# A change to a kernel

A Trainium2 kernel in raw Bass. Each change is traced through the code before it is run; then its result is given, and at the end why.

## The inputs

From the reference program:

~~~python
D_MODEL = 1024
BATCH = 1
SEQ = 256
DEPTH = 1
CHUNK = 64
PLE_DIM = 256
BRANCH_WIDTH = D_MODEL // 2
N_BRANCH = 4
SG_BLOCK = 128
SG_GROUPS = 4
SG_WIDTH = BRANCH_WIDTH
GLA_HEADS = 4
GLA_DK = 64
GLA_DV = BRANCH_WIDTH // GLA_HEADS
GLA_RANK = 16
GLA_TAU = 16.0
ATT_HEADS = 8
ATT_HD = BRANCH_WIDTH // ATT_HEADS
ATT_BAND = 9
MAX_REL = 256
REL_TABLE = CHUNK + MAX_REL
CONV_WIDTH = BRANCH_WIDTH
CONV_K = 31
D_FF = 4 * D_MODEL
EPS = 1e-6
NEG_INF = -1e30
IN_SPLITS = (SG_WIDTH, SG_WIDTH,
             GLA_HEADS * GLA_DK, GLA_HEADS * GLA_DK, GLA_HEADS * GLA_DV, GLA_HEADS * GLA_DV, GLA_RANK,
             ATT_HEADS * ATT_HD, ATT_HEADS * ATT_HD, ATT_HEADS * ATT_HD,
             CONV_WIDTH, CONV_WIDTH)
IN_COLS = 2 * SG_WIDTH + 2 * GLA_HEADS * GLA_DK + 2 * GLA_HEADS * GLA_DV + GLA_RANK + 3 * ATT_HEADS * ATT_HD + 2 * CONV_WIDTH
M_HEADS = 4
M_HEAD_DIM = 128
M_WIDTH = M_HEADS * M_HEAD_DIM
M_CONV = 4
M_CHUNK = 64
A_HEADS = 8
A_HEAD_DIM = 64
N_MOD = 6
def setup_inputs(seed=0):
    out = dict(first_inputs(seed))
    for name, value in second_inputs(seed + 1).items():
        if name != "x":
            out[name + "_2"] = value
    return out
def setup_inputs(seed=0):
    import zlib
    import numpy as np
    out = dict(_drawn_inputs(seed))
    spreads = {}
    factors = {'sg_ln_g': 4.262,
     'sg_ln_b': 8.0,
     'gla_b_a': 4.42,
     'gla_norm_g': 3.788,
     'conv_dw_b': 4.11,
     'conv_ln_g': 3.356,
     'conv_ln_b': 8.0,
     'b_gate': 8.0,
     'norm3_g': 8.0,
     'b_ple_gate': 8.0,
     'ada_b_2': 2.75,
     'norm1_g_2': 8.0,
     'norm2_g_2': 8.0,
     'normf_g_2': 26.611,
     'conv_b_2': 175.21,
     'm_norm_g_2': 31.552}
    for name, (base, spread) in spreads.items():
        noise = np.random.default_rng([zlib.crc32(name.encode()), seed]).standard_normal(out[name].shape)
        drawn = base * np.exp(spread * noise) if base else spread * noise
        out[name] = jnp.asarray(drawn.astype(out[name].dtype))
    for name, factor in factors.items():
        out[name] = (out[name] * factor).astype(out[name].dtype)
    return out
~~~

## The kernel

This version passes the check below. Parts that the changes do not touch are left out, as marked.

~~~python
from contextlib import ExitStack
import numpy as np
import concourse.bass as bass
from concourse import mybir
F32 = mybir.dt.float32
F32R = mybir.dt.float32r
I32 = mybir.dt.int32
ALU = mybir.AluOpType
ACT = mybir.ActivationFunctionType
AXX = mybir.AxisListType.X
D = 1024
T = 256
KD = 8
# ... lines 14 to 16 left out
EPS = 1e-6
# ... lines 18 to 88 left out
    off, at = {}, 0
# ... lines 90 to 119 left out
def slab_ends():
    out, u = {}, 0
    for name, (kind, w, lead, c0, m, K) in zip(NAMES, plan()):
# ... lines 123 to 127 left out
        else:
            u += m // 128 * K
# ... lines 130 to 135 stand in the diff
    "sg": ([14, 14], [8, 11, 12, 15, 16, 22, 24, 25, 26], [9, 23, 24]),
    "gla": ([19, 25, 28, 30, 32, 32, 34, 39], [20, 22, 24, 27, 29, 31, 36, 38, 41, 43],
            [20, 21, 22, 25, 33, 34, 37, 39, 42]),
    "att": ([n for h in range(4) for n in (44 + 6 * h, 48 + 6 * h, 50 + 6 * h)],
            [n for h in range(4) for n in (45 + 6 * h, 47 + 6 * h, 51 + 6 * h)],
# ... lines 141 to 151 stand in the diff
    "rope": [186, 188, 190, 192],
    "att2": [n for h in range(4) for n in (196 + 5 * h, 197 + 5 * h, 199 + 5 * h)] + [215],
# ... lines 154 to 159 left out
    def up(self, *name, by=1):
        self.n += by
        for each in (name if isinstance(name[0], tuple) else (name,)):
            self.value[each] = self.n
        return self.h, by
    def at(self, *name):
        return self.h, self.value[name] if self.fixed else 0
# ... lines 167 to 171 left out
    def wait_ge(self, h, value):
        if self.seen.get(h.name, 0) < value:
            self.seen[h.name] = value
            self.engine.wait_ge(h, value)
# ... lines 176 to 180 left out
def build(nc, A, out):
    ctx = ExitStack()
    COFF, NCOL = columns()
    PLAN = dict(zip(NAMES, plan()))
# ... lines 185 to 187 left out
    for name, after in STEPS.items():
        for of, each in zip(steps, after if isinstance(after, tuple) else (after,) * 3):
# ... lines 190 to 195 stand in the diff
        every = []
        def signals(names):
            of = [Signal(ctx.enter_context(nc.semaphore(name))) for name in names.split()]
            every.extend(of)
            return of
# ... lines 201 to 203 left out
        cols = sb("cols", [128, NCOL])
        mats = sb("mats", [128, NMAT])
        ones = sb("ones", [128, 128])
        cosT = sb("cosT", [128, T])
        sinT = sb("sinT", [128, T])
        H = sb("H", [128, KD, T])
        Ahi = sb("Ahi", [128, KD, T], F32R)
        Alo = sb("Alo", [128, KD, T], F32R)
        mod = sb("mod", [128, 48])
        modg = sb("modg", [128, 24])
        shb = sb("shb", [128, 8])
        t512 = [sb(f"t512_{i}", [128, 512]) for i in range(2)]
        nrm = sb("nrm", [128, 5 * T])
        acc, aw, std = nrm[:, 0:T], nrm[:, T:2 * T], nrm[:, 2 * T:3 * T]
        rbc, rbc2 = nrm[:, 3 * T:4 * T], nrm[:, 4 * T:5 * T]
        hv = [t512[i][:, j * T:(j + 1) * T] for i in range(2) for j in range(2)]
        banks = [ctx.enter_context(nc.psum_tensor(f"bank{i}", [128, 512], F32)) for i in range(8)]
        p1 = ExitStack()
        s1 = lambda name, shape, dt=F32: sb(name, shape, dt, p1)
        TB = s1("TB", [128, 8, 384])
        bc1 = s1("bc1", [128, 1792])
        sgw = s1("sgw", [128, 4, 128])
        wa2 = s1("wa2", [16, 256])
        gates = s1("gates", [128, 8, T])
        merged = s1("merged", [128, 8, T])
        u_t = merged[:, 0:4, :]
# ... lines 230 to 235 stand in the diff
        gq = s1("gq", [128, 2, T])
        gr = s1("gr", [128, 4, T])
        aT = nrm[:, 0:T]
        la = s1("la", [128, 2, 256])
        lb = s1("lb", [128, 2, 256])
        aq = s1("aq", [128, 4, T])
        ak = s1("ak", [128, 4, T])
        av = s1("av", [128, 2, 512])
# ... lines 244 to 250 stand in the diff
        P1 = s1("P1", [128, 2, 384])
        stat2 = s1("stat2", [128, 16])
        p1.close()
        p2 = ExitStack()
# ... lines 255 to 271 stand in the diff
        s3 = lambda name, shape, dt=F32: sb(name, shape, dt, p3)
# ... lines 273 to 279 left out
        ifg = s3("ifg", [128, T])
# ... lines 281 to 311 left out
        ident = mat("I")
        pairv = lambda b: b[:, :].rearrange("p (j t) -> p j t", j=2)
        flat = lambda t, p: t[:, 2 * p:2 * p + 2, :].rearrange("p a t -> p (a t)")
        half = lambda j: slice(j * T, (j + 1) * T)
# ... lines 316 to 320 left out
        x_in = signals("x0 x1 x2 x3")
        ar_in = signals("ar0 ar1 ar2")
        g1_in, cols_in, mats_in, bc1_in, sgw_in, wa2_in, tb_in, pos_in, pT_in, bc2_in, stored = signals(
            "g1 cols_l mats_l bc1_l sgw_l wa2_l tb_l pos_l pT_l bc2_l stored")
        hi, lo_v, mm, drained_s, drained_v = signals("hi lo_v mm drained_s drained_v")
        sq, added, summed, root, rstd = signals("sq added summed root rstd")
        ones_v, pad_g, sgm_g, tbm_g, mpad_g = signals("ones_v pad_g sgm_g tbm_g mpad_g")
        xh_s, xh_v = signals("xh_s xh_v")
        xa_m, xa_s, xa_v = signals("xa_m xa_s xa_v")
        xb_m, xb_s, xb_v = signals("xb_m xb_s xb_v")
# ... lines 331 to 334 left out
        emb_s, emb_v, emb_m = signals("emb_s emb_v emb_m")
        conv_v, conv_s, conv_pe = signals("conv_v conv_s conv_pe")
        sg_v, sg_s, sg_pe = signals("sg_v sg_s sg_pe")
        gla_v, gla_s, gla_pe = signals("gla_v gla_s gla_pe")
        att_v, att_s, att_pe = signals("att_v att_s att_pe")
# ... lines 340 to 346 stand in the diff
        ml_v, ml_s, ml_pe, rope_v, rope_pe = signals("ml_v ml_s ml_pe rope_v rope_pe")
        mo_s, gab_s, merge2_v, merge2_s = signals("mo_s gab_s merge2_v merge2_s")
        zg_v, zg_s, fg_s, out_v = signals("zg_v zg_s fg_s out_v")
# ... lines 350 to 356 left out
        def sync_program(sp):
            w = Waiting(sp)
            def load_slab(s):
                if s >= NRAW:
                    w.wait_ge(*hi.at(s - NRAW))
                    w.wait_ge(*low(s - NRAW))
                sp.dma_start(raw[:, s % NRAW, :], A["stream"][s]).then_inc(*raw_in[s % NRAW].up(s, by=16))
            def fetch(n):
# ... lines 365 to 371 stand in the diff
                fetch(1)
                for n in range(48):
                    fetch(n + 2)
                    yield
            tasks = {"ada": ada()}
            def load_x(p):
                sp.dma_start(H[:, 2 * p:2 * p + 2, :], A["xT"][:, 2 * p:2 * p + 2, :]).then_inc(*x_in[p].up("in", by=16))
            load_x(0)
# ... lines 380 to 385 stand in the diff
            load_slab(2)
            sp.dma_start(cols[:, 8:NCOL], A["cols"][:, 8:NCOL]).then_inc(*cols_in.up("in", by=16))
            load_slab(3)
            load_slab(4)
            sp.dma_start(mats[:, :], A["mats"]).then_inc(*mats_in.up("in", by=16))
            for s in range(5, 7):
                load_slab(s)
            for name in NAMES:
                if name == "gq":
                    sp.dma_start(TB[:, :, :], A["TB"]).then_inc(*tb_in.up("in", by=16))
                if name == "ff1":
                    w.wait_ge(*mm.at("wo", 3))
                    sp.dma_start(posi, A["pos"]).then_inc(*pos_in.up("in", by=16))
# ... lines 399 to 405 stand in the diff
                        continue
# ... lines 407 to 413 stand in the diff
                        sp.dma_start(bc1[:, :], A["bc1"]).then_inc(*bc1_in.up("in", by=16))
                        sp.dma_start(sgw[:, :, :], A["sgw"]).then_inc(*sgw_in.up("in", by=16))
                        sp.dma_start(wa2[:, :], A["wa2"]).then_inc(*wa2_in.up("in", by=16))
            for p in range(4):
                w.wait_ge(*out_v.at(p))
                sp.dma_start(out[:, 2 * p:2 * p + 2, :], H[:, 2 * p:2 * p + 2, :]).then_inc(*stored.up(p, by=16))
            w.wait_ge(*stored.at(3))
        def tensor_program(pe):
            w = Waiting(pe)
            def total(tag, b):
                w.wait_ge(*ones_v.at("set"))
                w.wait_ge(*added.at(tag, 3))
                pe.matmul(banks[b][:, 0:T], ones[:, :], acc, start=True, stop=True).then_inc(*summed.up(tag))
            def r1():
                w.wait_ge(*ones_v.at("set"))
                w.wait_ge(*added.at("r1", 3))
                for tt in range(2):
                    for j in range(2):
                        i = pe.matmul(banks[5][:, tt:tt + 1], t512[0][:, j * T + tt * 128:j * T + tt * 128 + 128],
                                      ones[:, 0:1], start=j == 0, stop=j == 1)
                i.then_inc(*summed.up("r1c"))
                for j in range(2):
                    i = pe.matmul(banks[3][:, 0:T], ones[:, :], t512[0][:, half(j)], start=j == 0, stop=j == 1)
                i.then_inc(*summed.up("r1"))
                yield
            def conv():
                w.wait_ge(*att_v.at("lo", 3))
                for ct in range(4):
                    w.wait_ge(*conv_v.at("tap", 30, ct))
                    i = pe.matmul(banks[3][:, 0:T], ones[:, :], cv[:, ct, :], start=ct == 0, stop=ct == 3)
                i.then_inc(*conv_pe.up("mean"))
                yield
                w.wait_ge(*conv_s.at("sq"))
                for ct in range(4):
                    i = pe.matmul(banks[3][:, 0:T], ones[:, :], ypad[:, ct, 0:T], start=ct == 0, stop=ct == 3)
                i.then_inc(*conv_pe.up("var"))
# ... lines 450 to 515 left out
            def att():
                for hp in range(4):
# ... lines 518 to 531 left out
                    for hf in range(2):
                        b, sp = banks[6 + hf], pbuf[hf][0]
# ... lines 534 to 541 left out
                    if hp:
                        w.wait_ge(*att_v.at("lo", hp - 1))
                    for hf in range(2):
                        h, pt = 2 * hp + hf, pbuf[hf][1]
                        o = banks[3][64 * hf:64 * hf + 64, 0:T]
                        w.wait_ge(*att_s.at("p", hp, hf))
                        pe.matmul(o, av[:, 0, h * 64:(h + 1) * 64], pt[:, 0:256], start=True, stop=False,
                                  skip_group_check=True)
# ... lines 550 to 571 stand in the diff
                for tt in range(2):
                    i = pe.transpose(banks[3][:, tt * 128:tt * 128 + 128], ifg[:, tt * 128:(tt + 1) * 128], ident)
                i.then_inc(*ifg_pe.up("t"))
                for _ in range(4):
# ... lines 576 to 581 left out
            def mlstm():
# ... lines 583 to 626 left out
            def rope():
                for p in range(4):
                    b = banks[5 + p % 2]
                    w.wait_ge(*drained("aqk", p))
                    if p >= 2:
                        w.wait_ge(*rope_v.at("m", p - 2))
                    for j in range(2):
                        i = pe.matmul(b[:, j * T:(j + 1) * T], mat("RT"), a8[:, 2 * p + j, :], start=True, stop=True)
                    i.then_inc(*rope_pe.up(p))
                    yield
            def att2():
                for hp in range(4):
# ... lines 639 to 652 left out
                    for hf in range(2):
                        b, sp = banks[5 + hf], pbuf2[hf][0]
# ... lines 655 to 662 left out
                    else:
                        w.wait_ge(*root.at("A"))
                    for hf in range(2):
# ... lines 666 to 668 left out
                        pe.matmul(o, av2[:, 0, h * 64:(h + 1) * 64], pt[:, 0:256], start=True, stop=False,
# ... lines 670 to 677 stand in the diff
                    w.wait_ge(*xh_v.at(k))
                    return Yhi[1 + k // 4][:, k % 4, :], Ylo[1 + k // 4][:, k % 4, :]
                if name == "br0":
                    w.wait_ge(*sg_s.at("hi", k // 2))
                    w.wait_ge(*sg_v.at("lo", k // 2))
                    return Yhi[0][:, k, :], Ylo[0][:, k, :]
                if name == "br1":
                    w.wait_ge(*gla_s.at("hi", k))
# ... lines 686 to 798 left out
            for name in NAMES[1:]:
                kind, _, _, _, m, K = PLAN[name]
                if kind == "T":
                    bs = [bank(name, tt) for tt in range(2)]
                    for k in range(K):
                        xh, xl = ready(name, k)
                        wh, wl = weights(m // 128)
                        for tt in range(2):
# ... lines 807 to 811 left out
                            if of:
                                i.then_inc(*mm.up(*of))
# ... lines 814 to 817 left out
                for p in range(-(-m // 2)):
                    nt = min(2, m - 2 * p)
                    b = bank(name, p)
# ... lines 821 to 827 stand in the diff
                        os = [b[:, half(j)] for j in range(2)]
                    for k in range(K):
                        xh, xl = ready(name, k)
                        for j in range(nt):
# ... lines 832 to 839 left out
                            if of:
                                i.then_inc(*mm.up(*of))
                            if u % SLAB == 0 and not last:
# ... lines 843 to 850 stand in the diff
                if name == "ple":
                    total("r3", 3)
                if name == "dn":
                    total("r5", 3)
        def vector_program(v):
# ... lines 856 to 866 left out
            def add_squares(tag, p, t):
                w.wait_ge(*sq.at(tag, p))
                if p:
                    w.wait_ge(*added.at(tag, p - 1))
                    v.tensor_tensor(acc, acc, t[:, 0:T], ALU.add).then_inc(*added.up(tag, p, 0))
                    w.wait_ge(*added.at(tag, p, 0))
                    v.tensor_tensor(acc, acc, t[:, T:2 * T], ALU.add).then_inc(*added.up((tag, p)))
                else:
                    v.tensor_tensor(acc, t[:, 0:T], t[:, T:2 * T], ALU.add).then_inc(*added.up((tag, p)))
            def reciprocal(tag, dst):
                w.wait_ge(*root.at(tag))
                v.reciprocal(dst, std).then_inc(*rstd.up(tag))
# ... lines 879 to 907 left out
            def r1():
                w.wait_ge(*root.at("r1c"))
                v.reciprocal(stat[:, 10:12], stat[:, 8:10]).then_inc(*rstd.up("r1c"))
                reciprocal("r1", rbc)
                yield
            def xa():
                w.wait_ge(*rstd.at("r1"))
                yield from split_x(lambda k: col("n1g", k), rbc, xa_m, xa_s, xa_v,
                                   lambda k: Ahi[:, k, :], lambda k: Alo[:, k, :])
# ... lines 917 to 925 left out
                            v.tensor_scalar(o, y, c, col("cb", ct), ALU.mult, ALU.add).then_inc(*conv_v.up("tap", j, ct))
# ... lines 927 to 973 left out
                        v.tensor_tensor(ov, bv, bias, ALU.add).then_inc(*sg_v.up("add", gp, n))
# ... lines 975 to 1069 left out
            def att():
                w.wait_ge(*tbm_g.at("set"))
                for hp in range(4):
                    scores(hp, 4, pbuf, stat2, lambda h: TB[:, h, :], att_v, att_s, att_pe)
                    yield
                    weigh(hp, pbuf, stat2, att_v, att_s)
                    yield
                    w.wait_ge(*att_s.at("hi", hp))
                    v.tensor_tensor(Ylo[1][:, hp, :], banks[3][:, 0:T], Yhi[1][:, hp, :].bitcast(F32), ALU.subtract
                                    ).then_inc(*att_v.up("lo", hp))
                    yield
            def att2():
                for hp in range(4):
                    scores(hp, 5, pbuf2, stat3, lambda h: mat("CM", 384), att2_v, att2_s, att2_pe)
                    yield
                    weigh(hp, pbuf2, stat3, att2_v, att2_s)
                    yield
                    yield
                    w.wait_ge(*att2_s.at("hi", hp))
                    v.tensor_tensor(Yalo[:, hp, :], t512[1 - hp % 2][:, 0:T], Yahi[:, hp, :].bitcast(F32),
                                    ALU.subtract).then_inc(*att2_v.up("lo", hp))
            def trig():
# ... lines 1092 to 1099 left out
                for dst, shift in ((sinT, 0.0), (cosT, hp)):
# ... lines 1101 to 1117 left out
                    w.wait_ge(*trig_v.at("top", shift))
                    v.tensor_scalar(o, o, -3.1415925, None, ALU.max).then_inc(*trig_v.up("angle", shift))
# ... lines 1120 to 1143 stand in the diff
                for i, (sc, gn) in enumerate(((8, "m1g"), (32, "m2g"))):
                    o = modg[:, 8 * i:8 * i + 8]
# ... lines 1146 to 1157 stand in the diff
            def x4():
# ... lines 1159 to 1167 stand in the diff
                                           op0=ALU.mult, op1=ALU.mult).then_inc(*res_v.up("fin", k))
                    if k % 2:
                        yield
            def mconv():
                w.wait_ge(*mpad_g.at("set"))
# ... lines 1173 to 1296 left out
            def rope():
                for p in range(4):
# ... lines 1299 to 1312 left out
                    if p < 2:
# ... lines 1314 to 1321 stand in the diff
                                              in1=hi_[:, k, 0:T].bitcast(F32), op0=ALU.mult, op1=ALU.subtract)
            def gain(tag, p, of):
                w.wait_ge(*(drained_v if tag == "wo" else res_v).at(tag, p))
# ... lines 1325 to 1327 left out
            def ahead(tag, p, g, hi_, lo_):
                w.wait_ge(*(drained_v if tag == "wo2" else res_v).at(tag, p))
                for k in (2 * p, 2 * p + 1):
                    w.wait_ge(*ah_s.at(tag, k))
                    scaled_low(k, g(k), hi_, lo_).then_inc(*ah_v.up((tag, k)))
            def shift(tag, src, hi_, lo_):
                for c in (T, T + 1):
                    w.wait_ge(*shift_s.at(tag, c))
# ... lines 1336 to 1355 stand in the diff
                if name == "br0":
# ... lines 1357 to 1407 left out
            def after_pair(name, p, b):
# ... lines 1409 to 1431 left out
                elif name == "ff2":
# ... lines 1433 to 1441 left out
                    add_squares("r3", p, t512[0])
                elif name == "pg":
                    t = araw[:, p % 3, 0:512]
                    w.wait_ge(*mm.at(name, p))
                    w.wait_ge(*rstd.at("r3"))
# ... lines 1447 to 1460 stand in the diff
                elif name == "mv":
                    w.wait_ge(*mm.at(name, p))
                    w.wait_ge(*bc2_in.at("in"))
                    v.tensor_tensor(mv[:, p, :], b[:, :], bc2[:, :], ALU.add).then_inc(*drained_v.up((name, p)))
                elif name == "pa":
                    w.wait_ge(*mm.at(name, p))
# ... lines 1467 to 1501 left out
            def after(name):
                if name == "ff1":
                    w.wait_ge(*emb_s.at("hi"))
# ... lines 1505 to 1520 stand in the diff
                    fin_b(1)
                if name == "pm":
                    shift("wo2", mod[:, 24:32], hi0, lo0)
# ... lines 1524 to 1552 left out
            v.tensor_tensor(t512[0][:, :], t512[0][:, :], t512[1][:, :], ALU.add).then_inc(*added.up("r1", 1))
            w.wait_ge(*sq.at("r1", 3))
            v.tensor_tensor(scr[:, 0:512], scr[:, 0:512], scr[:, 512:1024], ALU.add).then_inc(*added.up("r1", 2))
            w.wait_ge(*added.at("r1", 2))
            v.tensor_tensor(t512[0][:, :], t512[0][:, :], scr[:, 0:512], ALU.add).then_inc(*added.up("r1", 3))
# ... lines 1558 to 1570 left out
        def scalar_program(a):
# ... lines 1572 to 1581 left out
            def square(tag, p, t):
                a.activation(t, H[:, 2 * p:2 * p + 2, :], ACT.Square).then_inc(*sq.up((tag, p)))
# ... lines 1584 to 1612 left out
            def xa():
                yield from split_x(xa_m, xa_s, lambda k: Ahi[:, k, :])
# ... lines 1615 to 1690 left out
            def att():
                for hp in range(4):
                    exps(hp, pbuf, stat2, att_v, att_s)
                    yield
                    turned(hp, 6, pbuf, att_s, att_pe)
                    yield
                    w.wait_ge(*att_pe.at("o", hp, 1))
                    a.activation(Yhi[1][:, hp, :], banks[3][:, 0:T], ACT.Copy).then_inc(*att_s.up("hi", hp))
                    yield
            def att2():
                for hp in range(4):
# ... lines 1702 to 1707 left out
                    if hp >= 2:
                        w.wait_ge(*att2_v.at("lo", hp - 2))
                    w.wait_ge(*att2_pe.at("o", hp, 1))
                    a.activation(t, banks[7][:, 0:T], ACT.Identity, bias=col("bav", hp)).then_inc(*att2_s.up("o", hp))
                    w.wait_ge(*att2_s.at("o", hp))
# ... lines 1713 to 1736 stand in the diff
            def mconv():
                for p in range(4):
                    yield
                    yield
                    w.wait_ge(*mqk_v.at(p, 3, 1))
                    m = mqk[:, 2 * p:2 * p + 2, :]
                    a.activation(m, m, ACT.Silu).then_inc(*mqk_s.up(p))
                    yield
            def ifg_task():
                w.wait_ge(*ifg_v.at("ift"))
                a.activation(lf[:, :, :], ift[:, :, 4:8], ACT.Abs).then_inc(*ifg_s.up("abs"))
                yield
                w.wait_ge(*ifg_s.at("abs"))
                a.activation(lf[:, :, :], lf[:, :, :], ACT.Exp, scale=-1.0).then_inc(*ifg_s.up("exp"))
                yield
                w.wait_ge(*ifg_s.at("exp"))
                a.activation(lf[:, :, :], lf[:, :, :], ACT.Ln, bias=1.0).then_inc(*ifg_s.up("ln"))
                yield
            def mlstm():
                for hp in range(2):
# ... lines 1757 to 1775 left out
                    for i in range(2):
                        w.wait_ge(*ml_pe.at("n", hp, i))
                        a.activation(hsc[:, i, 0, :], banks[3 + i][:, 0:T], ACT.Sqrt, scale=1.0 / 128, bias=col("eps")
                                     ).then_inc(*ml_s.up("root", hp, i))
                    yield
                    for i in range(2):
                        h = 2 * hp + i
                        w.wait_ge(*ml_v.at("y", h))
# ... lines 1784 to 1790 stand in the diff
                for k in (2 * p, 2 * p + 1):
                    a.activation(Ahi[:, k, :], H[:, k, :], ACT.Copy, scale=col(of, k)).then_inc(*ga_s.up((tag, k)))
            def ahead(tag, p, g, hi_):
                w.wait_ge(*(drained_v if tag == "wo2" else res_v).at(tag, p))
                w.wait_ge(*mod_v.at("gg"))
                for k in (2 * p, 2 * p + 1):
                    a.activation(hi_[:, k, 0:T], H[:, k, :], ACT.Copy, scale=g(k)).then_inc(*ah_s.up((tag, k)))
# ... lines 1798 to 1813 left out
            def after_pair(name, p, b):
# ... lines 1815 to 1863 left out
                elif name == "ple":
                    w.wait_ge(*emb_v.at("lo"))
                    copied(name, p, b[:, :], ple[:, pair, :], ACT.Copy)
                elif name == "pg":
                    t = araw[:, p % 3, 0:512]
                    w.wait_ge(*drained_v.at(name, p))
                    for j in range(2):
# ... lines 1871 to 1879 stand in the diff
                    a.activation(std, banks[6][:, 0:T], ACT.Sqrt, scale=1.0 / D, bias=col("eps2")
                                 ).then_inc(*aw_s.up("root"))
                elif name == "mq1":
                    w.wait_ge(*mm.at(name, p))
# ... lines 1884 to 1926 left out
            def after(name):
# ... lines 1928 to 1959 left out
                if name == "zu0":
# ... lines 1961 to 1967 left out
                    a.activation(flat(Uhi, 0), sg_[:, 0, :], ACT.Copy).then_inc(*xu_s.up(0))
                if name == "dn":
                    square_root("r5", 3)
            def first_high(k):
                w.wait_ge(*x_in[k // 2].at("in"))
# ... lines 1973 to 1979 stand in the diff
                c = slice(q * 512, q * 512 + 512)
                w.wait_ge(*first_in[q].at("in"))
                a.activation(whi[:, 0, c], raw[:, 0, c], ACT.Copy).then_inc(*hi.up(("half", q), (q - 1,)))
# ... lines 1983 to 2001 left out
        def gpsimd_program(g):
            w = Waiting(g)
            g.memset(ypad[:, :, 0:30], 0.0).then_inc(*pad_g.up("set"))
            w.wait_ge(*pad_g.at("set"))
            w.wait_ge(*sgw_in.at("in"))
            g.memset(sgw[64:128, :, 0:64], 0.0).then_inc(*sgm_g.up("set"))
            w.wait_ge(*sgm_g.at("set"))
            w.wait_ge(*tb_in.at("in"))
            g.memset(TB[0:64, :, 64:128], NEG).then_inc(*tbm_g.up("first"))
            w.wait_ge(*tbm_g.at("first"))
# ... lines 2012 to 2018 stand in the diff
        for program, _ in programs:
# ... lines 2020 to 2081 left out
    half = 32
# ... lines 2083 to 2127 left out
    A = {n: nc.dram_tensor("in_" + n, a.shape, mybir.dt.from_np(a.dtype), kind="ExternalInput").ap()
         for n, a in arrays.items()}
# ... lines 2130 to 2134 left out
~~~

## The check

Each version is built for the chip and then run in the instruction-level simulator with its race detector on. The run must end, and the outputs must be finite and agree with the reference within bounds. A version can fail by a data race, a semaphore race, a deadlock, NaN or inf, wrong values, a read of memory that it has not written, or a refusal by the build. The simulator fills memory that was never written with NaN and refuses most reads of bytes that still belong to an earlier tile.

## Change 1, to the kernel above

~~~diff
--- before.py
+++ after.py
@@ -130,6 +130,8 @@
             if u % SLAB == 0:
                 out[name, 0] = out[name, 1] = u // SLAB - 1
     return out
+ADA = [66, 68, 70, 72, 74, 77, 79, 81] + [97 + i * 13 // 10 for i in range(40)]
+SUMS = [ADA[8 * b + 7] + 1 for b in range(6)]
 STEPS = {
     "r1": ([3], [4], [3, 5]),
     "xa": ([], [5, 6, 7, 8, 9], [5, 6, 7, 8]),
@@ -141,11 +143,13 @@
             [n for h in range(4) for n in (45 + 6 * h, 48 + 6 * h, 50 + 6 * h)]),
     "conv": ([73, 77], [*(n for n in range(18, 72) if n not in (36, 41, 63, 64)), 75, 79, 80, 81, 82, 83],
              [73, 75, 77, 79, 80, 81, 82]),
-    "trig": [98, 100, 102, 104, 106, 108],
-    "ada": [97 + b + b // 4 for b in range(48)] + [157, 158, 159, 160, 160.5, 161, 161.5],
-    "r2": [98, 99, 100],
+    "trig": ([], [98, 100, 102, 104, 106, 108], [104, 110]),
+    "ada": ([], ADA, [58]),
+    "sums": (SUMS, [n + 1 for n in SUMS] + [SUMS[5] + 3], []),
+    "r2": ([98], [96, 100, 101], [98]),
     "xb": [172, 173, 174, 174],
-    "final": [179, 182, 185, 188, 191],
+    "A": ([181], [177, 178, 180, 184], [175, 178, 179, 182]),
+    "final": ([], [185, 187, 189, 191], []),
     "mconv": [*range(175, 187)],
     "ifg": [181, 182, 183, 184, 186],
     "mlstm": [186, 187, 189, 192, 193, 194, 200, 201, 202, 204, 207, 208, 209, 209],
@@ -190,6 +194,9 @@
             for n in each:
                 of.setdefault(n, []).append(name)
     pe_steps, v_steps, s_steps = steps
+    sp_steps = {}
+    for n in ADA:
+        sp_steps.setdefault(n, []).append("ada")
     with ctx:
         def sb(name, shape, dt=F32, c=ctx):
             return c.enter_context(nc.sbuf_tensor(name, shape, dt))
@@ -230,6 +237,7 @@
         vt = merged[:, 4:8, :].rearrange("p (a b) t -> p a (b t)", a=2)
         Yhi = [s1(f"Yhi{i}", [128, 4, T], F32R) for i in range(3)]
         Ylo = [s1(f"Ylo{i}", [128, 4, T], F32R) for i in range(3)]
+        St = s1("St", [128, 4, 2, 128])
         Zhi, Zlo = (Yhi[1], Yhi[2]), (Ylo[1], Ylo[2])
         gk = s1("gk", [128, 2, 256])
         gv = s1("gv", [128, 2, 512])
@@ -244,7 +252,6 @@
         ypad = s1("ypad", [128, 4, 30 + T])
         cv = s1("cv", [128, 4, T])
         cg = s1("cg", [128, 4, T])
-        St = s1("St", [128, 4, 2, 128])
         dec = s1("dec", [128, 2, 4])
         stat = s1("stat", [128, 16])
         scr = s1("scr", [128, 1024])
@@ -255,17 +262,19 @@
         s2 = lambda name, shape, dt=F32: sb(name, shape, dt, p2)
         Fhi = s2("Fhi", [128, 32, T], F32R)
         Flo = s2("Flo", [128, 32, T], F32R)
-        aacc = s2("aacc", [128, 6 * D])
+        Bhi = s2("Bhi", [128, 2, T], F32R)
         araw = s2("araw", [128, 3, 1024])
-        csil = s2("csil", [128, 8])
-        Bhi = s2("Bhi", [128, 2, T], F32R)
+        aacc0 = s2("aacc0", [128, 1024])
+        aacc1 = s2("aacc1", [128, 1024])
         Blo = s2("Blo", [128, 2, T], F32R)
         ple = s2("ple", [128, 8, T])
         ftmp = s2("ftmp", [128, 512])
         p2.close()
         posi, ki = ple[:, 0, :].bitcast(I32), ple[:, 1, :].bitcast(I32)
         ang, kf, pT = ple[:, 2, :], ple[:, 3, :], ple[:, 4:6, :]
-        g2 = modg[:, 16:24]
+        g2, csil = modg[:, 16:24], shb
+        aacc = (aacc0, aacc1)
+        aw2 = nrm[:, 0:2 * T]
         xb_ = Fhi[:, :, :].rearrange("p a t -> p (a t)")[:, 0:16 * (T + 2)].rearrange("p (h k t) -> p h k t", h=2, k=8)
         hib, lob = xb_[:, 0], xb_[:, 1]
         p3 = ExitStack()
@@ -340,7 +349,7 @@
         att2_v, att2_s, att2_pe = signals("att2_v att2_s att2_pe")
         gate_s, merge_v, merge_s = signals("gate_s merge_v merge_s")
         res_v, trig_v, trig_s = signals("res_v trig_v trig_s")
-        ada_v, ada_s, ada_pe, mod_v = signals("ada_v ada_s ada_pe mod_v")
+        ada_v, ada_s, ada_pe, red_v, mod_v, mod_s = signals("ada_v ada_s ada_pe red_v mod_v mod_s")
         r2_v, aw_v, aw_pe, aw_s, rb_v = signals("r2_v aw_v aw_pe aw_s rb_v")
         shift_s, shift_v, mqk_v, mqk_s = signals("shift_s shift_v mqk_v mqk_s")
         fin_v, fin_s, ifg_v, ifg_s, ifg_pe = signals("fin_v fin_s ifg_v ifg_s ifg_pe")
@@ -365,7 +374,11 @@
                 if n < 48:
                     if n >= 3:
                         w.wait_ge(*ada_v.at(n - 3))
-                    sp.dma_start(araw[:, n % 3, :], A["ada"][n // 6, :, (n % 6) * 1024:(n % 6) * 1024 + 1024]
+                    else:
+                        w.wait_ge(*gla_s.at("hi", 3))
+                        w.wait_ge(*gla_v.at("lo", 3))
+                        w.wait_ge(*gla_pe.at("o", 1))
+                    sp.dma_start(araw[:, n % 3, :], A["ada"][n % 8, :, (n // 8) * 1024:(n // 8) * 1024 + 1024]
                                  ).then_inc(*ar_in[n % 3].up(n, by=16))
             def ada():
                 fetch(0)
@@ -380,6 +393,8 @@
             for q in range(2):
                 c = slice(q * 512, q * 512 + 512)
                 sp.dma_start(raw[:, 0, c], A["stream"][0][:, c]).then_inc(*first_in[q].up("in", by=16))
+                if q == 0:
+                    load_x(1)
             load_slab(1)
             load_x(2)
             load_x(3)
@@ -399,7 +414,7 @@
                     sp.dma_start(pT, A["pT"]).then_inc(*pT_in.up("in", by=16))
                 if name == "mq0":
                     w.wait_ge(*mm.at("pg", 3))
-                    w.wait_ge(*added.at("A", 3))
+                    w.wait_ge(*aw_v.at(3))
                     sp.dma_start(bc2[:, :], A["bc2"]).then_inc(*bc2_in.up("in", by=16))
                 for what, n in EVENTS[name]:
                     if what == "pair":
@@ -407,7 +422,7 @@
                     for s in ((7, 8) if n == 1 else (n + 7,)):
                         if n >= 1 and n == int(n) and s < NS:
                             load_slab(int(s))
-                    for task in v_steps.get(n, ()):
+                    for task in sp_steps.get(n, ()):
                         if task in tasks:
                             next(tasks[task], None)
                     if n == 7:
@@ -550,22 +565,27 @@
                         pe.matmul(o[:, 128:256], av[:, 1, h * 64:(h + 1) * 64], pt[:, 256:384], start=False,
                                   stop=True, skip_group_check=True).then_inc(*att_pe.up("o", hp, hf))
                     yield
-            def ada():
-                for _ in range(48):
-                    yield
-                for g in range(12):
-                    b = banks[4 + g % 4]
-                    w.wait_ge(*ada_v.at(42 + g // 2))
-                    if g >= 4:
-                        w.wait_ge(*ada_v.at("red", g - 4))
-                    for j in range(4):
-                        c = (4 * g + j) * 128
-                        i = pe.transpose(b[:, j * 128:(j + 1) * 128], aacc[:, c:c + 128], ident)
-                    i.then_inc(*ada_pe.up(g))
-                    if g % 2:
-                        yield
+            def sums():
+                for cb in range(6):
+                    w.wait_ge(*mats_in.at("in"))
+                    w.wait_ge(*ada_v.at(8 * cb + 7))
+                    if cb:
+                        w.wait_ge(*red_v.at(cb - 1))
+                    else:
+                        w.wait_ge(*att_s.at("p", 3, 1))
+                    for j in range(8):
+                        i = pe.transpose(banks[6 + j // 4][:, j % 4 * 128:j % 4 * 128 + 128],
+                                         aacc[cb % 2][:, j * 128:j * 128 + 128], ident)
+                    i.then_inc(*ada_pe.up(cb))
+                    yield
             def r2():
                 total("r2", 3)
+                yield
+            def normed():
+                w.wait_ge(*added.at("A", 3))
+                for j in range(2):
+                    i = pe.matmul(banks[7][:, 0:T], ones[:, :], t512[0][:, half(j)], start=j == 0, stop=j == 1)
+                i.then_inc(*summed.up("A"))
                 yield
             def ifg_task():
                 w.wait_ge(*drained("mif", 0))
@@ -670,8 +690,8 @@
                                   skip_group_check=True)
                         pe.matmul(o[:, 128:256], av2[:, 1, h * 64:(h + 1) * 64], pt[:, 256:384], start=False,
                                   stop=True, skip_group_check=True).then_inc(*att2_pe.up("o", hp, hf))
-            tasks = {"r1": r1(), "conv": conv(), "sg": sg(), "gla": gla(), "att": att(), "ada": ada(), "r2": r2(),
-                     "ifg": ifg_task(), "mlstm": mlstm(), "rope": rope(), "att2": att2()}
+            tasks = {"r1": r1(), "conv": conv(), "sg": sg(), "gla": gla(), "att": att(), "sums": sums(), "r2": r2(),
+                     "A": normed(), "ifg": ifg_task(), "mlstm": mlstm(), "rope": rope(), "att2": att2()}
             def ready(name, k):
                 if name in UNNORMED:
                     w.wait_ge(*xh_s.at(k))
@@ -821,7 +841,7 @@
                     if wide:
                         second = 5 if (name, p) in (("mq0", 1), ("zu0", 0)) else 4
                         os = [b[:, 0:T + 2], banks[second][:, 0:T + 2]]
-                        w.wait_ge(*(ada_v.at("red", 11) if name == "mq0" else ml_s.at("root", 1, 1)))
+                        w.wait_ge(*(red_v.at(5) if name == "mq0" else ml_s.at("root", 1, 1)))
                         if name == "zu0":
                             w.wait_ge(*att2_s.at("p", 3, 0))
                     else:
@@ -843,8 +863,9 @@
                                 tick()
                     if (name, p) == ("mq0", 0):
                         w.wait_ge(*aw_v.at(3))
-                        pe.matmul(banks[6][:, 0:T], ones[:, :], aw, start=True, stop=True).then_inc(*aw_pe.up("aw"))
-                        total("A", 7)
+                        for j in range(2):
+                            i = pe.matmul(banks[6][:, 0:T], ones[:, :], aw2[:, half(j)], start=j == 0, stop=j == 1)
+                        i.then_inc(*aw_pe.up("aw"))
                     if (name, p) == ("zg0", 0):
                         total("r4", 3)
                     tick()
@@ -1120,24 +1141,30 @@
                     yield
             def ada():
                 w.wait_ge(*ada_s.at("c"))
-                for n in range(48):
-                    k, cb, i = n // 6, n % 6, n % 3
-                    o = aacc[:, cb * 1024:(cb + 1) * 1024]
-                    w.wait_ge(*ar_in[i].at(n))
-                    if k == 0:
-                        v.tensor_scalar(o, araw[:, i, :], csil[:, k:k + 1], None, ALU.mult).then_inc(*ada_v.up(n))
-                    else:
-                        w.wait_ge(*ada_v.at(n - 6))
-                        v.scalar_tensor_tensor(out=o, in0=araw[:, i, :], scalar=csil[:, k:k + 1], in1=o,
-                                               op0=ALU.mult, op1=ALU.add).then_inc(*ada_v.up(n))
-                    yield
-                for g in range(12):
-                    w.wait_ge(*ada_pe.at(g))
-                    v.tensor_reduce(mod[:, 4 * g:4 * g + 4], banks[4 + g % 4][:, :].rearrange("p (a c) -> p a c", a=4),
-                                    AXX, ALU.add).then_inc(*ada_v.up("red", g))
-                    if g % 2:
+                for cb in range(6):
+                    for k in range(8):
+                        n, o = 8 * cb + k, aacc[cb % 2][:, :]
+                        w.wait_ge(*ar_in[n % 3].at(n))
+                        if k == 0:
+                            if cb >= 2:
+                                w.wait_ge(*ada_pe.at(cb - 2))
+                            elif cb:
+                                w.wait_ge(*mm.at("wo", 3))
+                            v.tensor_scalar(o, araw[:, n % 3, :], csil[:, k:k + 1], None, ALU.mult).then_inc(*ada_v.up(n))
+                        else:
+                            w.wait_ge(*ada_v.at(n - 1))
+                            v.scalar_tensor_tensor(out=o, in0=araw[:, n % 3, :], scalar=csil[:, k:k + 1], in1=o,
+                                                   op0=ALU.mult, op1=ALU.add).then_inc(*ada_v.up(n))
                         yield
-                w.wait_ge(*ada_v.at("red", 11))
+            def sums():
+                for cb in range(6):
+                    w.wait_ge(*ada_pe.at(cb))
+                    for j in range(2):
+                        i = v.tensor_reduce(mod[:, 8 * cb + 4 * j:8 * cb + 4 * j + 4],
+                                            banks[6 + j][:, :].rearrange("p (a c) -> p a c", a=4), AXX, ALU.add)
+                    i.then_inc(*red_v.up(cb))
+                    yield
+                w.wait_ge(*red_v.at(5))
                 v.tensor_tensor(mod[:, :], mod[:, :], cols[:, COFF["adab"]:COFF["adab"] + 48], ALU.add
                                 ).then_inc(*mod_v.up("mod"))
                 w.wait_ge(*mod_v.at("mod"))
@@ -1146,12 +1173,21 @@
                     v.tensor_scalar(o, mod[:, sc:sc + 8], 1.0, None, ALU.add).then_inc(*mod_v.up("one", i))
                     w.wait_ge(*mod_v.at("one", i))
                     v.tensor_tensor(o, o, cols[:, COFF[gn]:COFF[gn] + 8], ALU.mult).then_inc(*mod_v.up("gain", i))
+                fg = cols[:, COFF["fg"]:COFF["fg"] + 8]
+                w.wait_ge(*mod_v.at("gain", 0))
+                v.tensor_tensor(modg[:, 0:8], modg[:, 0:8], fg, ALU.mult).then_inc(*mod_v.up("gg"))
+                yield
             def r2():
+                fg = cols[:, COFF["fg"]:COFF["fg"] + 8]
+                v.tensor_tensor(g2, fg, fg, ALU.mult).then_inc(*mod_v.up("fg2"))
+                w.wait_ge(*mod_v.at("fg2"))
+                v.tensor_scalar(g2, g2, EPS, None, ALU.add).then_inc(*mod_v.up("g2"))
                 yield
                 reciprocal("r2", rbc)
                 yield
                 w.wait_ge(*rstd.at("r2"))
                 v.tensor_tensor(rbc2, rbc, rbc, ALU.mult).then_inc(*r2_v.up("sq"))
+                yield
             def xb():
                 w.wait_ge(*rb_v.at("rb"))
                 yield from split_shifted(lambda k: modg[:, k:k + 1], lambda k: mod[:, k:k + 1], rbc2, xb_m, xb_s, xb_v)
@@ -1159,9 +1195,18 @@
                 w.wait_ge(*rstd.at("r4"))
                 yield from split_shifted(lambda k: modg[:, 8 + k:9 + k], lambda k: mod[:, 24 + k:25 + k], rbc,
                                          x4_m, x4_s, x4_v)
+            def normed():
+                w.wait_ge(*sq.at("A", 1))
+                v.tensor_tensor(t512[0][:, :], t512[0][:, :], t512[1][:, :], ALU.add).then_inc(*added.up("A", 1))
+                yield
+                for p in (2, 3):
+                    w.wait_ge(*added.at("A", p - 1))
+                    w.wait_ge(*sq.at("A", p))
+                    v.tensor_tensor(t512[0][:, :], t512[0][:, :], t512[1][:, :], ALU.add).then_inc(*added.up("A", p))
+                    yield
+                reciprocal("A", rbc)
+                yield
             def final():
-                reciprocal("A", rbc)
-                yield
                 w.wait_ge(*rstd.at("A"))
                 for k in range(8):
                     v.scalar_tensor_tensor(out=H[:, k, :], in0=H[:, k, :], scalar=col("fg", k), in1=rbc,
@@ -1314,8 +1359,8 @@
                         w.wait_ge(*rope_v.at("sum", p))
                         v.tensor_scalar(a, a, 0.125, None, ALU.mult).then_inc(*rope_v.up("done", p))
                     yield
-            tasks = {"r1": r1(), "xa": xa(), "conv": conv(), "sg": sg(), "gla": gla(), "att": att(), "trig": trig(), "ada": ada(),
-                     "r2": r2(), "xb": xb(), "final": final(), "mconv": mconv(), "ifg": ifg_task(), "mlstm": mlstm(),
+            tasks = {"r1": r1(), "xa": xa(), "conv": conv(), "sg": sg(), "gla": gla(), "att": att(), "trig": trig(), "ada": ada(), "sums": sums(),
+                     "r2": r2(), "xb": xb(), "A": normed(), "final": final(), "mconv": mconv(), "ifg": ifg_task(), "mlstm": mlstm(),
                      "rope": rope(), "att2": att2(), "x4": x4()}
             def scaled_low(k, g, hi_, lo_, tile=None):
                 return v.scalar_tensor_tensor(out=lo_[:, k, 0:T], in0=H[:, k if tile is None else tile, :], scalar=g,
@@ -1336,20 +1381,14 @@
                     v.tensor_tensor(lo_[:, :, c], src, hi_[:, :, c].bitcast(F32), ALU.subtract
                                     ).then_inc(*shift_v.up(tag, c))
             def weighted(p):
-                t = araw[:, p % 2, 512:1024]
-                w.wait_ge(*sq.at("A", p))
-                for j in range(2):
-                    k = 2 * p + j
-                    if k:
-                        w.wait_ge(*aw_v.at("k", k - 1))
-                        i = v.scalar_tensor_tensor(out=aw, in0=t[:, half(j)], scalar=g2[:, k:k + 1], in1=aw,
-                                                   op0=ALU.mult, op1=ALU.add)
+                if p:
+                    w.wait_ge(*sq.at("aw", p))
+                    if p > 1:
+                        w.wait_ge(*aw_v.at(p - 1))
                     else:
-                        w.wait_ge(*mod_v.at("g2"))
                         w.wait_ge(*summed.at("r3"))
-                        i = v.tensor_scalar(aw, t[:, half(j)], g2[:, k:k + 1], None, ALU.mult)
-                    i.then_inc(*aw_v.up(("k", k), (p,)))
-                add_squares("A", p, t)
+                    v.tensor_tensor(aw2, araw[:, 0, 512:1024] if p == 1 else aw2, araw[:, p % 2, 512:1024], ALU.add
+                                    ).then_inc(*aw_v.up(p))
             def gate_pair(name, p, b):
                 g, mg = gates[:, 2 * p:2 * p + 2, :], merged[:, 2 * p:2 * p + 2, :]
                 w.wait_ge(*gate_s.at(name[2], p // 2))
@@ -1447,14 +1486,17 @@
                     for j in range(2):
                         i = v.tensor_tensor(t[:, half(j)], b[:, half(j)], rbc, ALU.mult)
                     i.then_inc(*drained_v.up((name, p)))
+                    if p:
+                        ahead("pg", p - 1, lambda k: modg[:, k:k + 1], hib, lob)
+                        weighted(p - 1)
                     w.wait_ge(*emb_s.at("pg", p))
                     v.tensor_tensor(ple[:, pair, :], ple[:, pair, :], t.rearrange("p (j t) -> p j t", j=2), ALU.mult
                                     ).then_inc(*emb_m.up(p))
                     w.wait_ge(*emb_m.at(p))
                     v.tensor_tensor(H[:, pair, :], H[:, pair, :], ple[:, pair, :], ALU.add).then_inc(*res_v.up(name, p))
-                    ahead("pg", p, lambda k: modg[:, k:k + 1], hib, lob)
-                    if p:
-                        weighted(p - 1)
+                    if p == 3:
+                        ahead("pg", p, lambda k: modg[:, k:k + 1], hib, lob)
+                        weighted(p)
                 elif (name, p) == ("mq0", 0):
                     w.wait_ge(*aw_s.at("root"))
                     v.reciprocal(rbc2, std).then_inc(*rb_v.up("rb"))
@@ -1505,16 +1547,7 @@
                     v.tensor_tensor(Blo[:, :, :], pT, Bhi[:, :, :].bitcast(F32), ALU.subtract).then_inc(*emb_v.up("lo"))
                 if name == "ple":
                     reciprocal("r3", rbc)
-                    fg = cols[:, COFF["fg"]:COFF["fg"] + 8]
-                    v.tensor_tensor(g2, fg, fg, ALU.mult).then_inc(*mod_v.up("fg2"))
-                    w.wait_ge(*mod_v.at("fg2"))
-                    v.tensor_scalar(g2, g2, EPS, None, ALU.add).then_inc(*mod_v.up("g2"))
-                    w.wait_ge(*mod_v.at("gain", 1))
-                    v.tensor_tensor(modg[:, 0:8], modg[:, 0:8], fg, ALU.mult).then_inc(*mod_v.up("gg"))
-                    w.wait_ge(*mod_v.at("gg"))
                     shift("pg", mod[:, 0:8], hib, lob)
-                if name == "pg":
-                    weighted(3)
                 if name == "mq0":
                     next(tasks["xb"], None)
                     fin_b(0)
@@ -1713,24 +1746,30 @@
                     a.activation(Yahi[:, hp, :], t, ACT.Copy).then_inc(*att2_s.up("hi", hp))
             def trig():
                 for dst, shift, name in ((sinT, 0.0, "sin"), (cosT, float(np.float32(np.pi / 2)), "cos")):
-                    yield
-                    yield
                     w.wait_ge(*trig_v.at("angle", shift))
                     a.activation(dst[:, :], dst[:, :], ACT.Sin).then_inc(*trig_s.up(name))
                     yield
             def ada():
-                w.wait_ge(*mm.at("wo", 3))
                 a.activation(csil[:, :], cols[:, COFF["c"]:COFF["c"] + 8], ACT.Silu).then_inc(*ada_s.up("c"))
                 yield
             def r2():
-                yield
                 square_root("r2", 3)
+                w.wait_ge(*mod_v.at("g2"))
+                a.activation(g2, g2, ACT.Sqrt).then_inc(*mod_s.up("g2"))
                 yield
             def xb():
                 yield from split_shifted(lambda k: mod[:, k:k + 1], xb_m, xb_s)
             def x4():
                 yield from split_shifted(lambda k: mod[:, 24 + k:25 + k], x4_m, x4_s)
-            def final():
+            def normed():
+                w.wait_ge(*xb_v.at(7))
+                square("A", 0, t512[0][:, :])
+                square("A", 1, t512[1][:, :])
+                yield
+                for p in (2, 3):
+                    w.wait_ge(*added.at("A", p - 1))
+                    square("A", p, t512[1][:, :])
+                    yield
                 w.wait_ge(*rb_v.at("rb"))
                 square_root("A", 7)
                 yield
@@ -1784,7 +1823,7 @@
                         a.activation(Ymhi[:, h, :], hsc[:, i, 1, :], ACT.Copy).then_inc(*ml_s.up("hi", h))
                     yield
             tasks = {"r1": r1(), "xa": xa(), "conv": conv(), "sg": sg(), "gla": gla(), "att": att(), "trig": trig(), "ada": ada(),
-                     "r2": r2(), "xb": xb(), "final": final(), "mconv": mconv(), "ifg": ifg_task(), "mlstm": mlstm(),
+                     "r2": r2(), "xb": xb(), "A": normed(), "mconv": mconv(), "ifg": ifg_task(), "mlstm": mlstm(),
                      "att2": att2(), "x4": x4()}
             def gain(tag, p, of):
                 w.wait_ge(*(drained_v if tag == "wo" else res_v).at(tag, p))
@@ -1871,9 +1910,13 @@
                         i = a.activation(t[:, half(j)], t[:, half(j)], ACT.Sigmoid, bias=col("bple", 2 * p + j))
                     i.then_inc(*emb_s.up("pg", p))
                     ahead("pg", p, lambda k: modg[:, k:k + 1], hib)
+                    w.wait_ge(*mod_s.at("g2"))
                     if p >= 2:
-                        w.wait_ge(*added.at("A", p - 2))
-                    square("A", p, araw[:, p % 2, 512:1024])
+                        w.wait_ge(*aw_v.at(p - 1))
+                    for j in range(2):
+                        i = a.activation(araw[:, p % 2, 512 + j * T:512 + (j + 1) * T], H[:, 2 * p + j, :], ACT.Square,
+                                         scale=g2[:, 2 * p + j:2 * p + j + 1])
+                    i.then_inc(*sq.up("aw", p))
                 elif (name, p) == ("mq0", 0):
                     w.wait_ge(*rstd.at("r3"))
                     w.wait_ge(*aw_pe.at("aw"))
@@ -1973,7 +2016,8 @@
                 a.activation(Yhi[1 + k // 4][:, k % 4, :], H[:, k, :], ACT.Copy, scale=col("n1g", k)
                              ).then_inc(*xh_s.up(k))
             a.dma_start(cols[:, 0:8], A["cols"][:, 0:8]).then_inc(*g1_in.up("in", by=16))
-            a.dma_start(H[:, 2:4, :], A["xT"][:, 2:4, :]).then_inc(*x_in[1].up("in", by=16))
+            w.wait_ge(*ones_v.at("set"))
+            a.activation(stat[:, 14:15], ones[:, 0:1], ACT.Copy)
             w.wait_ge(*g1_in.at("in"))
             for q in range(2):
                 first_high(q)
@@ -2012,7 +2056,7 @@
             g.memset(TB[0:64, :, 320:384], NEG).then_inc(*tbm_g.up("set"))
             w.wait_ge(*tbm_g.at("set"))
             w.wait_ge(*mm.at("pg", 3))
-            w.wait_ge(*added.at("A", 3))
+            w.wait_ge(*aw_v.at(3))
             g.memset(mpad[:, :, 0:3], 0.0).then_inc(*mpad_g.up("set"))
         programs = ((sync_program, nc.sync), (tensor_program, nc.tensor), (vector_program, nc.vector),
                     (scalar_program, nc.scalar), (gpsimd_program, nc.gpsimd))
~~~

### Trace

1. Hunks in order.
 - STEPS: new `ADA`, `SUMS` and `A` entries. `trig`, `ada`, `r2` and `final` are retimed, and `sp_steps` is added.
 - Memory: `St` moves before `gk`. p2 is reordered with `aacc0`/`aacc1`, `csil` becomes `shb`, and `aw2 = nrm[:, 0:2T]`.
 - Signals: `red_v` and `mod_s` are new.
 - Sync: new ada waits and column-block-major fetches, `load_x(1)` moves here, and the bc2 wait becomes `aw_v.at(3)`.
 - PE: `sums` on banks 6 and 7, `normed` on bank 7, and aw as two accumulating matmuls on bank 6.
 - Vector: ada order, `sums`, g2 early in `r2`, `normed`, a new `weighted`, and the pg order.
 - Scalar: trig yields are gone, csil goes early, g2 takes a Sqrt, `normed` is new, squares are scaled, and a Copy into `stat[:, 14:15]` is added.
 - GPSIMD: the wait becomes `aw_v.at(3)`.

2. Layout in bytes per partition.
 - p1: TB 0, bc1 12288, sgw 19456, wa2 21504, gates 22528, merged 30720, Yhi 38912, Ylo 51200, St 63488, gk 67584, gv 69632, gq 73728, gr 75776, la 79872, lb 81920, aq 83968, ak 88064, av 92160, ypad 96256 to 100832.
 - p2: Fhi 0, Flo 32768, Bhi 65536, araw 67584, aacc0 79872, aacc1 83968, Blo 88064, ple 90112, ftmp 98304 to 100352.
 - So araw covers exactly gk, gv, gq and gr. aacc0 covers la and lb, and aacc1 covers aq.

3. Is the early araw DMA ordered behind GLA? `fetch(0..2)` waits on `gla_s.at("hi", 3)`, `gla_v.at("lo", 3)` and `gla_pe.at("o", 1)`. GLA's last vector step is 43 and the fetch starts at 66, so no stall cycle forms. The gla bodies are left out, but the names fit final outputs on all three engines. aacc0's first write follows `ar_in[0].at(0)`, so it inherits these waits.

4. Is aacc1 written while attention reads aq? n=8 (cb=1, k=0) waits `mm.at("wo", 3)`, behind all branch products. The old vector at step 97 already depended on that signal through `ada_s`, so the wait is reachable there. ple and Blo now lie over ak, av and ypad. The pos DMA waits on the same signal, and vector's angle work follows it.

5. ada ring and accumulators.
 - n=0: slot 0, read by tensor_scalar.
 - n=16 (step 107, cb=2) reuses aacc0 and waits `ada_pe.at(0)`, issued by PE at step 82.
 - n=24 (step 117) waits `ada_pe.at(1)`, issued at 107.
 - n=47 runs at 147, PE's last sum at 148, the last reduction at 149, and the tail of `sums` at 151, its seventh resume.
 - The DMA index `[n % 8, :, (n // 8) * 1024]` matches k and cb. Block cb's column j lands in `mod[8cb + j]`, as the old 4g + j did.

6. Banks 6 and 7. The first `sums` waits `att_s.at("p", 3, 1)`, the last scalar copy of turned probabilities out of them. Each later one waits `red_v.at(cb - 1)`, whose increment sits on the second of two reductions. Vector completes in strict FIFO order by the Trainium skill's PSUM page, so it covers both. Could ff1 or ff2 use bank 6 or 7? `bank()` is left out. Attention, conv and r1 already use 3, 5, 6 and 7 beside the main stream, but this stays unproved.

7. Step r2. Vector at 96 writes g2 = fg*fg + EPS with a wait between. Scalar at 98 waits `mod_v.at("g2")` and takes the root in place. Square with `scale=g2` then gives (fg² + EPS)·H², the old weighting. The reciprocal at 100 follows scalar's 98. rbc2 moves from 100 to 101; its reader is on a line left out.

8. Wait removed: vector's explicit wait on "gg" before shift and ahead. Does vector read unfinished gains? `ahead` waits `ah_s`, and scalar's ahead waits `mod_v.at("gg")`. The gg increment follows gain 1, so the x4 gains are covered too. shift reads `mod[:, 0:8]`, already waited as "mod" on vector.

9. pg loop.
 - p=0: scalar squares into araw 0 and vector sums nothing.
 - p=1: vector calls `weighted(0)`, which is empty.
 - p=2: vector issues `ahead` for 1 and `weighted(1)`, waiting `sq` aw 1 and `summed` r3, before `emb_s` pg 2. Scalar then waits `aw_v.at(1)` before overwriting araw 0.
 - p=3: `weighted(2)` comes first, scalar waits `aw_v.at(2)`, and `weighted(3)` closes after the residual add that scalar's ahead needs.
 - No cycle forms. aw2 overlays acc, and the r3 wait frees acc. PE waits `aw_v.at(3)`. The next acc writer comes after vector waits `aw_s` root, which follows PE's read.

10. bc2 and mpad now wait `aw_v.at(3)`. That increment follows the last ple read and the last araw read on vector. Closed for araw and ple.

11. normed.
 - Scalar at 175 waits `xb_v.at(7)` and fills both t512 tiles. Vector at 177 adds.
 - Scalar at 178 waits `added` A 1 and fills t512[1]. Vector at 178 adds.
 - Scalar at 179 repeats after `added` A 2, and vector adds at 180.
 - PE at 181 waits `added` A 3 and writes bank 7. That bank is free because the wide mq0 wait on `red_v.at(5)` came earlier.
 - Scalar at 182 waits `rb_v` before overwriting std. Vector at 184 takes the reciprocal, and `final` starts at 185 with four resumes for four yields.
 - Whether mconv or fin_b touches t512 is not printed.

12. Scalar trig: angles complete on vector at 102 and 108, and the new scalar steps 104 and 110 follow them. The start-up Copy waits `ones_v.at("set")`. Its column 14 lies outside the printed stat columns 8 to 11. H chunk 1 still signals `x_in[1]`.

13. csil in shb: written by scalar at 58, read by vector from 66 to 147. Other users of shb are not printed, so no fault can be derived.

14. Weighing: no printed line gives a race, cycle or wrong value. The riskiest new access is the araw DMA over gk, gv, gq and gr, closed by the three gla waits. Remaining doubt lies in unseen users of shb, of t512 and of banks 6 and 7. The forecast is a pass.

Verdict before the run: it passes the check (chance of passing: 77 in 100).

### Result

The version passed the check.

## Why change 1 passed

A near version deadlocked:

~~~text
DeadlockException: Deadlock detected!
simulate(): machine quiescent with 6 timeline(s) still parked — deadlock:
  Core 0: DVE waits for ACT, ACT waits for DVE.
  Core 0: DVE is stuck at I-10299 (EventSemaphore, just before kernel.py:886): hi (Sem125) is 104 and must be >= 105. ACT I-12399 (Activation, kernel.py:1613) would add 1, but comes 2 instructions after I-12396, where ACT is stuck; 194 more instructions would add to it.
  Core 0: ACT is stuck at I-12396 (Activation, kernel.py:1757): mod_v (Sem188) is 0 and must be >= 2. DVE I-10310 (TensorTensor, kernel.py:1182) would add 1, but comes 7 instructions after I-10299, where DVE is stuck; 7 more instructions would add to it.
[cut]
~~~

From that version to this one:

~~~diff
--- before.py
+++ after.py
@@ -147,5 +147,5 @@
     "ada": ([], ADA, [58]),
     "sums": (SUMS, [n + 1 for n in SUMS] + [SUMS[5] + 3], []),
-    "r2": ([98], [100, 101], [98]),
+    "r2": ([98], [96, 100, 101], [98]),
     "xb": [172, 173, 174, 174],
     "A": ([181], [177, 178, 180, 184], [175, 178, 179, 182]),
@@ -1183,4 +1183,5 @@
                 w.wait_ge(*mod_v.at("fg2"))
                 v.tensor_scalar(g2, g2, EPS, None, ALU.add).then_inc(*mod_v.up("g2"))
+                yield
                 reciprocal("r2", rbc)
                 yield
~~~

The fragile place is the new scalar `r2` at step 98. After `square_root("r2", 3)` it waits on `mod_v.at("g2")`, and vector raises that only in its own `r2`.

In the near version the vector steps were `[100, 101]`, so both g2 writes sat at 100. The message shows the ring. ACT is stuck with mod_v at 0, needing 2, one increment each for "fg2" and "g2". DVE is stuck earlier, needing `hi` 105 while it is 104. The ACT instruction that adds it comes 2 after the stuck one, and DVE's first mod_v increment comes 7 after its own stuck wait. That `hi` is likely the weight-split signal whose low half vector makes; its wait line is not printed.

The passing version uses `[96, 100, 101]` and puts a `yield` after the `g2` increment. g2 is then issued at 96, ahead of the `hi` wait that blocked DVE, while `reciprocal("r2", rbc)` stays at 100, after scalar's root at 98. The extra `yield` matters: with 96 alone, the reciprocal would move to 96 too and wait there for a root that scalar issues only at 98.

The rule comes from the message and the code: each engine runs its stream in order, so a wait must not precede work that its producer needs first.

On a chip. No chip run of this version is shown, and a pass in the simulator leaves that open.

The trace in hindsight. The forecast was right. No step states a falsehood. Step 7 touched the deciding place: it put g2 on vector at 96, scalar's wait at 98 and the reciprocal at 100. It treated them as data order only. It did not test whether vector could reach g2 without a later `hi` from scalar, so this margin was passed without being named, and step 14 chose the araw DMA as riskiest instead. The recounted layout, ADA steps (97, 107, 117, 147) and SUMS steps (82, 107, 148) hold. Steps 3, 6, 11 and 13 rested on left-out lines: the gla bodies, `bank()`, other t512 users and other shb users. The pass settles those doubts for the simulator only.

To carry over. When a change adds a wait between two engines that also hand weight slabs to each other, place the producer in the step table where its engine reaches it without a slab that the waiter makes only after that wait, as here before the waiter's step. Check that work sharing its generator, such as the reciprocal, is split off by a `yield` where it needs the waiter's result.
